# A change to a kernel

A Trainium2 kernel in raw Bass. Each change is traced through the code before it is run; then its result is given, and at the end why.

## The inputs

From the reference program:

~~~python
D_MODEL = 2048
BATCH = 1
SEQ = 256
DEPTH = 2
DEC_BATCH = 8
DEC_SEQ = 8
PAST_LEN = 2048
PAGE_SIZE = 128
N_A = DEPTH // 2
N_B = DEPTH - N_A
CONV_CH = D_MODEL
CONV_W = 3
N_HEADS = 16
N_KV = 4
GRP = N_HEADS // N_KV
HEAD_DIM = D_MODEL // N_HEADS
N_BRANCH = 3
BLK = 64
N_SEL = 16
WINDOW = 512
Q_BLK = 64
ROPE_THETA = 10000.0
EPS = 1e-6
NEG = -1e30
FORCE = 1e3
kernel_name = 'yoco_shortconv_nsa_step'
_drawn_inputs = setup_inputs
def setup_inputs(seed: int = 0) -> dict:
    key = jax.random.key(seed)
    ks = jax.random.split(key, 18)
    n_pages = PAST_LEN // PAGE_SIZE
    n_used = DEC_BATCH * n_pages
    n_pool = n_used + max(1, n_used // 4)
    win_buf = min(WINDOW, PAST_LEN)
    HD = N_HEADS * HEAD_DIM
    def nrm(k, shape, scale=1.0):
        return jax.random.normal(k, shape, jnp.float32) * scale
    return {
        'x_prompt': nrm(ks[0], (BATCH, SEQ, D_MODEL)),
        'x_sample': nrm(ks[1], (DEC_BATCH, DEC_SEQ, D_MODEL)),
        'state_conv': nrm(ks[2], (N_A, DEC_BATCH, CONV_W - 1, CONV_CH)),
        'cache_kv': nrm(ks[3], (n_pool, PAGE_SIZE, 4, N_KV, HEAD_DIM)),
        'state_win': nrm(ks[4], (DEC_BATCH, win_buf, 2, N_KV, HEAD_DIM)),
        'page_table': jax.random.permutation(ks[5], n_pool)[:n_used].reshape(DEC_BATCH, n_pages).astype(jnp.int32),
        'g_a': 1.0 + nrm(ks[6], (N_A, D_MODEL), 0.02),
        'w_in_a': nrm(ks[7], (N_A, D_MODEL, 4 * CONV_CH), D_MODEL ** -0.5),
        'conv_w': nrm(ks[8], (N_A, CONV_W, CONV_CH), CONV_W ** -0.5),
        'w_out_a': nrm(ks[9], (N_A, CONV_CH, D_MODEL), CONV_CH ** -0.5),
        'g_kv': 1.0 + nrm(ks[10], (D_MODEL,), 0.02),
        'w_kv': nrm(ks[11], (D_MODEL, N_BRANCH * 2 * N_KV * HEAD_DIM), D_MODEL ** -0.5),
        'g_k': 1.0 + nrm(ks[12], (N_BRANCH, HEAD_DIM), 0.02),
        'w_cmp': (1.0 + nrm(ks[13], (BLK, 2, N_KV), 0.1)) / BLK,
        'g_b': 1.0 + nrm(ks[14], (N_B, D_MODEL), 0.02),
        'w_qz': nrm(ks[15], (N_B, D_MODEL, 4 * HD + N_BRANCH * N_HEADS), D_MODEL ** -0.5),
        'g_q': 1.0 + nrm(ks[16], (N_B, HEAD_DIM), 0.02),
        'w_out_b': nrm(ks[17], (N_B, HD, D_MODEL), HD ** -0.5),
    }
def setup_inputs(seed=0):
    import zlib
    import numpy as np
    out = dict(_drawn_inputs(seed))
    spreads = {}
    factors = {'cache_kv': 3.613, 'g_kv': 2.858, 'g_k': 4.137, 'w_cmp': 8.0, 'g_b': 8.0, 'g_q': 8.0}
    for name, (base, spread) in spreads.items():
        noise = np.random.default_rng([zlib.crc32(name.encode()), seed]).standard_normal(out[name].shape)
        drawn = base * np.exp(spread * noise) if base else spread * noise
        out[name] = __import__('jax').numpy.asarray(drawn.astype(out[name].dtype))
    for name, factor in factors.items():
        out[name] = (out[name] * factor).astype(out[name].dtype)
    return out
~~~

## The kernel

This version passes the check below. Parts that the changes do not touch are left out, as marked.

~~~python
from contextlib import ExitStack
import numpy as np
import concourse.bass as bass
import concourse.mybir as mybir
F32 = mybir.dt.float32
FR = mybir.dt.float32r
BF16 = mybir.dt.bfloat16
I32 = mybir.dt.int32
ACT = mybir.ActivationFunctionType
ALU = mybir.AluOpType
AX = mybir.AxisListType
P = 128
D = 2048
KT = D // P
NP = 256
B, T = 8, 8
NS = B * T
NT = NP + NS
H, G = 16, 4
HD = 128
PAST, PAGE, BLK, WIN = 2048, 128, 64, 512
N_SEL = 16
NPG = PAST // PAGE
NBK = PAST // BLK
PBK = NP // BLK
MID = NBK - 2
# ... lines 27 to 33 left out
WSZ = KT // 4 * UNIT
GK = 2
GSZ = GK * UNIT
GPS = WSZ // GSZ
HS = 4
# ... lines 39 to 47 left out
class Chain:
    def __init__(self, eng, sem):
        self.eng, self.sem, self.base, self.n = eng, sem, 0, 0
    def __call__(self, ins):
        self.n += 1
        ins.then_inc(self.sem, 1)
        self.eng.wait_ge(self.sem, self.base + self.n)
    def enter(self, i, per):
        self.start, self.per = self.base + self.n, per
        self.base, self.n = i * per + self.start, 0
# ... lines 58 to 72 stand in the diff
    (x_prompt, x_sample, state_conv, cache_kv, state_win, page_table, g_a, w_in_a, conv_w, w_out_a,
     g_kv, w_kv, g_k, w_cmp, g_b, w_qz, g_q, w_out_b) = ins
    y_p, y_s, conv_p, conv_s, rows_p, rows_s, win_p, win_s = outs
    gates_dram, x1_dram = scratch
    with ExitStack() as ctx:
        def sem(name):
            return ctx.enter_context(nc.semaphore(name))
        ps = ctx.enter_context(nc.psum_tensor("ps", [P, 8, 512], F32))
        def sb(name, *shape, dt=F32):
            return ctx.enter_context(nc.sbuf_tensor(name, [P, *shape], dt))
        ident, ones, group, causal = (sb(n, P) for n in ("ident", "ones", "group", "causal"))
# ... lines 84 to 101 left out
        big = sb("big", BIG)
# ... lines 103 to 117 left out
        Sp = wring[:, WSZ:WSZ + 2048].rearrange("p (q a k) -> p q a k", q=2, a=4)
# ... lines 119 to 127 left out
        kTs = keep.take(2, G, NT)
# ... lines 129 to 161 left out
        zS = main.take(3, H, NS)
        oS = main.take(3, B, H * T)
        LATE = main.at
        KTb = main.take(G, 512)
# ... lines 166 to 172 stand in the diff
        ezm = main.take(2, NT)
        zgP = main.take(3, 2, NP)
        vst = main.take(2, 2, HD)
        pvst = main.take(HD)
        qst = main.take(2, NP)
        qSb = main.take(H * T)
        vcst, kcst = main.take(HD), main.take(P)
        msb = main.take(P)
        pcm, psc, bmask = main.take(P), main.take(NBK), main.take(NBK)
        pcT = main.take(H * T)
# ... lines 183 to 185 left out
        otmp = main.take(2, NP)
# ... lines 187 to 192 left out
        WN, SL, SN = WIN, WIN + NS, WIN + NS + PAST
# ... lines 194 to 204 left out
        hi_out, split_out, hn_raw, hn_hid = sem("hi_out"), sem("split_out"), sem("hn_raw"), sem("hn_hid")
        z_full = [sem(f"z_full{s}") for s in range(ZS)]
        v_full, v_used = [sem(f"v_full{s}") for s in range(VS)], sem("v_used")
        pg_full, pg_used = [sem(f"pg_full{s}") for s in range(CS)], sem("pg_used")
        c_out, h_used, e_out, zc_used, b_used, y_out = (sem(n) for n in (
            "c_out", "h_used", "e_out", "zc_used", "b_used", "y_out"))
        kc_out, vc_out = sem("kc_out"), sem("vc_out")
        kct_full, kct_out = sem("kct_full"), sem("kct_out")
        cs_full, cs_out = sem("cs_full"), sem("cs_out")
        x1_out = sem("x1_out")
        dchain, achain = sem("dchain"), sem("achain")
        cs_store, x1_store, kv_store, wcopy = (sem(n) for n in ("cs_store", "x1_store", "kv_store", "wcopy"))
        sqr_out, hs_full, hv_out, hsd_out, kn_out, rope_out, kcp_out = (sem(n) for n in (
            "sqr_out", "hs_full", "hv_out", "hsd_out", "kn_out", "rope_out", "kcp_out"))
        kt_full, kt_out, vt_out = sem("kt_full"), sem("kt_out"), sem("vt_out")
        pc_full, pc_out, pv_full, pv_out, vts_out = (sem(n) for n in ("pc_full", "pc_out", "pv_full", "pv_out", "vts_out"))
        wg_in, wg_out, g_full, ge_out, gd_out, gates_out = (sem(n) for n in ("wg_in", "wg_out", "g_full", "ge_out", "gd_out", "gates_out"))
        gb_full, gb_used = sem("gb_full"), sem("gb_used")
# ... lines 223 to 229 stand in the diff
        x1_back = sem("x1_back")
        ots_out, x2_out, y_full, y_free = sem("ots_out"), sem("x2_out"), sem("y_full"), sem("y_free")
        y_stored = [sem("y_stored0"), sem("y_stored1")]
        U_MIX, U_KV, U_QUERY, U_OUT = 64, 80, 104, 120
        G_Z = U_OUT * HALF
        ZG = 3 * KT // GK
        G_OUT = G_Z + B * ZG
        HDALL = H * HD
        def wload(sp, w, half, col, use, n):
            col = sp.snap(col)
            for q in range(2):
# ... lines 241 to 243 left out
                sp.dma_start(slot[s], w[row:row + D // 4, bass.ds(col, UNIT)]
                             .rearrange("(k p) c -> p k c", p=P)).then_inc(w_full[s], 16)
        def empty_t(eng, copy, n, i):
# ... lines 247 to 253 stand in the diff
                ins = copy(KTb[:, g, :], ps[:, bank, :])
            elif kind in ("probs_win", "probs_sel"):
                ins = copy(PT[c % 2], four)
# ... lines 257 to 278 left out
        def _(sp):
# ... lines 280 to 337 left out
            def zload(i, use):
                u, kk, s = use // 8, use % 8, use % ZS
                col = sp.snap(i * UNIT + (1 + u) * HDALL)
                sp.wait_ge(split_out, i * ZG + (G_Z + WS * GPS - ZS + use + 1))
                sp.dma_start(zslot[s], w_qz[0, kk * GK * P:(kk + 1) * GK * P, bass.ds(col, UNIT)]
                             .rearrange("(k p) c -> p k c", p=P)).then_inc(z_full[s], 16)
            def page_of(i, j):
                return sp.value_load(ptab[0:1, bass.ds(i * NPG + j, 1)], min_val=0, max_val=cache_kv.shape[0] - 1)
            def vload(i, use, first, window, chunk, part, which, pages=None):
                s = use % VS
                if first and s == 0:
                    sp.wait_ge(split_out, WS * GPS + G_Z)
                if first and s == 1:
                    sp.wait_ge(wg_out, 2)
                if first and s == VS - 1:
                    sp.wait_ge(x1_store, 16)
                    sp.wait_ge(hn_out, PIECES * NORM_B)
                srcs = []
                for k in range(2):
                    j = 4 * chunk + 2 * part + k
                    if window:
                        src = state_win[bass.ds(i, 1), j * P:(j + 1) * P, which].rearrange("o l g d -> (o l) (g d)")
                    else:
                        src = cache_kv[bass.ds(pages[j], 1), :, 2 + which].rearrange("o l g d -> (o l) (g d)")
                    srcs.append(src)
                sp.wait_ge(v_used, i * V_USES + use + 1)
                for k in range(2):
                    sp.dma_start(vslot[s][:, k, :], srcs[k]).then_inc(v_full[s], 16)
            def gload(i, u):
                row = sp.snap(i * 2 + u * H)
                if u or not isinstance(i, int):
                    sp.wait_ge(gb_used, i * 3 + u)
                sp.dma_start(gbc, gates_dram[bass.ds(row, 2), :].rearrange("(o h) t -> o h t", o=1)
# ... lines 371 to 399 stand in the diff
            def out_load(i, n, first):
                if first and n == 2:
                    sp.wait_ge(ots_out, 4)
                    sp.dma_start(xT, x1_dram.rearrange("p (k t) -> p k t", k=KT)).then_inc(x1_back, 16)
                for q in range(2):
# ... lines 405 to 407 left out
                    elif first and n == 0:
                        sp.wait_ge(t_full, (B - 1) * NTU + NTU - 1)
# ... lines 410 to 423 left out
        def _(pool):
            pool.sem_inc(split_out, WS * GPS)
            pool.sem_inc(w_used, HS)
# ... lines 427 to 430 left out
            pool.sem_inc(vt_out, 3)
            pool.sem_inc(v_used, VS)
# ... lines 433 to 439 stand in the diff
                pool.wait_ge(hi_out, g + 1)
                nc.gpsimd.tensor_tensor(w_lo[:, h], raw, as_f32(w_hi[:, h]), ALU.subtract).then_inc(split_out, 1)
            def split(g, raw, h):
                pool.wait_ge(w_used, g + 1)
                pool.sem_inc(wait_carrier, 1)
                nc.gpsimd.tensor_scalar(w_hi[:, h], raw, 1.0, 0.0, ALU.mult, ALU.add).then_inc(hi_out, 1)
# ... lines 446 to 454 left out
            def zsplit(i, n):
                pool.wait_ge(z_full[n % ZS], i * (16 * ZG // ZS) + 16 * (n // ZS + 1))
                split(i * ZG + (G_Z + n), zslot[n % ZS], n % HS)
            def stage_sample(i):
                nc.gpsimd.tensor_copy(vcst, vcN[:, bass.ds(i, 1)].rearrange("p o d -> p (o d)")).then_inc(st_sample, 1)
                nc.gpsimd.tensor_copy(kcst, kcT[:, bass.ds(i, 1)].rearrange("p o n -> p (o n)")).then_inc(st_sample, 1)
                nc.gpsimd.tensor_copy(qSb, qS[:, bass.ds(i, 1), :].rearrange("p o c -> p (o c)")).then_inc(st_sample, 1)
            def step(i, more):
                pool.wait_ge(m_full, i * NMU + 1)
                nc.gpsimd.tensor_copy(qst, qP[:, bass.ds(i * 2, 2), :]).then_inc(st_prompt, 1)
# ... lines 465 to 476 stand in the diff
            for n in range(HS):
                zsplit(0, n)
            pool.wait_ge(rope_out, 15)
# ... lines 480 to 482 left out
            pool.wait_ge(gates_out, 16)
# ... lines 484 to 492 left out
        def _(pe):
            def mm(out, lhsT, rhs, start=True, stop=True, **kw):
                return nc.tensor.matmul(out, lhsT, rhs, start=start, stop=stop, **kw)
            def tr(out, in_):
                n = in_.shape[0]
                return nc.tensor.transpose(out, in_, ident[0:n, 0:n])
# ... lines 499 to 528 left out
            def half_unit(g0, bank, half, filled=0, aside=None):
                for g in range(HALF):
# ... lines 531 to 533 left out
                    for t in range(2):
                        for k in range(GK):
                            kt = half * 8 + g * GK + k
# ... lines 537 to 592 left out
            with pe.Fori(0, 3) as i:
                for n in range(8):
# ... lines 595 to 602 left out
                    else:
# ... lines 604 to 607 left out
                        for g in range(HALF):
                            split_wait(i * 32 + ((U_KV + n) * HALF + g))
                            for tt, (t0, nt) in enumerate(TOK):
                                for k in range(GK):
                                    kt = half * 8 + g * GK + k
# ... lines 613 to 654 left out
            with pe.Fori(0, B) as i:
                t_at = [0]
                def t_bank(known_free=False):
                    n = t_at[0]
                    t_at[0] += 1
                    if not known_free:
                        pe.wait_ge(t_free, i * NTU + n + 1)
                    return 4 + n % 2
                def t_emptied(kind, c, g):
                    pe.wait_ge(t_free, i * NTU + T_USES.index((kind, c, g)) + 3)
                def m_bank(n):
                    pe.wait_ge(m_free, i * NMU + n)
# ... lines 667 to 673 stand in the diff
                            kt = kk * GK + k
                            last = products(ps[:, 2 * (u % 2) + t, 0:NT], granule(part, k, slice(t * P, (t + 1) * P)),
                                            (hn_hi[:, kt, :], hn_lo[:, kt, :]), kt == 0, kt == KT - 1)
                    last.then_inc(w_used, 1)
                def keys(c, g):
                    for h in range(2):
                        use = KEY_USE[c] + h
                        if g == 0:
                            pe.wait_ge(v_full[use % VS], i * (32 * V_USES // VS) + 32 * (use // VS + 1))
                    bank = t_bank()
                    for p in range(4):
                        last = tr(ps[:, bank, p * P:(p + 1) * P], vslot[(KEY_USE[c] + p // 2) % VS][:, p % 2, g * HD:(g + 1) * HD])
                        if g == G - 1 and p == 1:
                            last.then_inc(v_used, 1)
                    last.then_inc(t_full, 1)
                def scores(c):
                    pe.wait_ge(s_free, i * NSU + c + 1)
                    for g in range(G):
                        t_emptied("keys", c, g)
                        last = mm(ps[32 * g:32 * g + 32, 6, :], qSb[:, 32 * g:32 * g + 32], KTb[:, g, :])
                        if g == 0:
                            last.then_inc(v_used, 1)
                    last.then_inc(s_full, 1)
                def pv(use, probs, start, last_chunk=False):
                    for p in range(4):
                        s = (use + p // 2) % VS
                        if p == 3 and last_chunk:
                            t_emptied("probs_new", 0, 0)
                        if p % 2 == 0:
                            pe.wait_ge(v_full[s], i * (32 * V_USES // VS) + 32 * ((use + p // 2) // VS + 1))
                        for g in range(G):
                            last = mm(ps[32 * g:32 * g + 32, 7, 0:HD], probs[:, p, 32 * g:32 * g + 32],
                                      vslot[s][:, p % 2, g * HD:(g + 1) * HD], start=start and p == 0, stop=False, skip_group_check=True)
                        if p % 2 == 1:
                            last.then_inc(v_used, 1)
                def pv_new(br):
                    for g in range(G):
                        last = mm(ps[32 * g:32 * g + 32, 7, 0:HD], PTn[0:NS, br, 32 * g:32 * g + 32],
                                  vts[0:NS, br, 2, g * HD:(g + 1) * HD], start=False, stop=True, skip_group_check=True)
                    last.then_inc(m_full, 1)
                def prompt_scores(qt, t):
                    pe.wait_ge(s_free, i * NSU + CHUNKS + qt * 2 + t + 1)
                    nk = (qt + 1) * P
                    for br in range(2):
# ... lines 718 to 769 stand in the diff
                    for t in range(2):
# ... lines 771 to 829 stand in the diff
            last.then_inc(os_full, 1)
            def turn(u):
# ... lines 832 to 849 left out
        def _(dve):
            v = nc.vector
            link = Chain(dve, dchain)
# ... lines 853 to 953 left out
            def head_norm(q, gain, outs_, before):
# ... lines 955 to 960 left out
                two = lambda a: a.unsqueeze(1).to_broadcast([a.shape[0], 2, NT])
# ... lines 962 to 1007 left out
            with dve.Fori(0, B) as i:
                link.enter(i, PER_MAIN)
                st = lambda a, n=1: stat[:, a:a + n]
                def m_copy(n, out, in_):
                    dve.wait_ge(m_full, i * NMU + n + 1)
                    v.tensor_copy(out, in_).then_inc(m_free, 1)
                    dve.wait_ge(m_free, i * NMU + n + 1)
# ... lines 1015 to 1017 left out
                def normalise(a, probs):
                    link(v.reciprocal(st(a + 2), st(a + 1)))
                    return v.tensor_scalar(probs, probs, st(a + 2), None, ALU.mult)
                def output(n, br, total):
                    link(v.reciprocal(total, total))
# ... lines 1023 to 1038 stand in the diff
                    v.tensor_tensor(S[:, SL + lo * BLK:SL + (lo + 8) * BLK].rearrange("p (n l) -> p n l", l=BLK),
                                    ps[:, 6, :].rearrange("p (n l) -> p n l", l=BLK),
                                    bmask[:, lo:lo + 8].unsqueeze(2).to_broadcast([P, 8, BLK]), ALU.add).then_inc(s_free, 1)
                    dve.wait_ge(s_free, i * NSU + c + 2)
                    end = lo * BLK + 8 * BLK + (NS if c == 4 else 0)
                    link(v.tensor_reduce(st(SMAX + c - 1), S[:, SL + lo * BLK:SL + end], AX.X, ALU.max))
                dve.wait_ge(m_full, i * NMU + 1 + 1)
                nm = newmask[:, bass.ds(i, 1), :].rearrange("p o s -> p (o s)")
                v.tensor_tensor(msb, ps[:, 7, 0:P], own[:], ALU.add)
                v.tensor_tensor(S[:, WN:WN + NS], ps[:, 7, P:P + NS], nm, ALU.add)
                v.tensor_tensor(S[:, SN:SN + NS], ps[:, 7, P + NS:P + 2 * NS], nm, ALU.add).then_inc(m_free, 1)
                dve.wait_ge(m_free, i * NMU + 1 + 1)
# ... lines 1051 to 1064 stand in the diff
                link(v.tensor_tensor(eq, s_i, s_j, ALU.is_equal))
                link(v.tensor_tensor(eq, eq, tri[:], ALU.mult))
                link(v.tensor_tensor(gt, gt, eq, ALU.add))
                v.memset(bmask[:, 0:1], 0.0)
                v.memset(bmask[:, NBK - 1:NBK], 0.0)
                link(v.tensor_reduce(bmask[:, 1:1 + MID], gt, AX.X, ALU.add))
# ... lines 1071 to 1083 stand in the diff
                    s_wait(CHUNKS + 2 * qt + t)
                    bank = ps[:, 6, :].rearrange("p (a k) -> p a k", a=2)
                    if qt:
                        v.tensor_copy(Sp[:, qt, 2 * t:2 * t + 2, 0:P], bank[:, :, 0:P])
                    v.tensor_tensor(Sp[:, qt, 2 * t:2 * t + 2, qt * P:(qt + 1) * P], bank[:, :, qt * P:(qt + 1) * P],
                                    causal[:].unsqueeze(1).to_broadcast([P, 2, P]), ALU.add).then_inc(s_free, 1)
                def prompt_max(qt):
                    dve.wait_ge(s_free, i * NSU + CHUNKS + 2 * qt + 3)
                    link(v.tensor_reduce(st(16 + 4 * qt, 4), Sp[:, qt, :, 0:(qt + 1) * P], AX.X, ALU.max, negate=True))
                    v.tensor_scalar(st(16 + 4 * qt, 4), st(16 + 4 * qt, 4), SCALE, None, ALU.mult).then_inc(pexp_in, 1)
                def prompt_scale(qt):
                    dve.wait_ge(pexp_out, i * 3 + qt + 1)
                    link(v.reciprocal(st(32 + 4 * qt, 4), st(24 + 4 * qt, 4)))
                    a = Sp[:, qt, :, 0:(qt + 1) * P]
                    v.tensor_tensor(a, a, st(32 + 4 * qt, 4).unsqueeze(2).to_broadcast([P, 4, (qt + 1) * P]), ALU.mult).then_inc(pp_ready, 1)
                dve.wait_ge(m_full, i * NMU + 7 + 1)
# ... lines 1100 to 1102 left out
                v.tensor_tensor(pcs4, ps[:, 7, 0:4 * PBK].rearrange("p (q t n) -> p q t n", q=2, t=2), mask(pcmask), ALU.add).then_inc(m_free, 1)
                dve.wait_ge(m_free, i * NMU + 7 + 1)
# ... lines 1105 to 1113 left out
                prompt_scale(1)
                dve.wait_ge(pexp_out, i * 3 + 3)
                link(v.tensor_reduce(st(44, 4), pcs, AX.X, ALU.add))
# ... lines 1117 to 1135 stand in the diff
                for br in range(3):
                    for hb in range(2):
                        bs = slice(4 * hb, 4 * hb + 4)
                        o = oS[:, 0, bs, cols] if br == 0 else ps[:, 4 + 2 * (br - 1) + hb, :].rearrange("p (b c) -> p b c", b=4)[:, :, cols]
# ... lines 1140 to 1144 left out
                v.tensor_tensor(oTs[:, heads], oTs[:, heads], oadd[:, heads], ALU.add).then_inc(ots_out, 1)
# ... lines 1146 to 1158 left out
        def _(act):
            s = nc.scalar
            link = Chain(act, achain)
# ... lines 1162 to 1263 left out
            for br in range(3):
                for c, src in ((0, kto), (1, vto)):
# ... lines 1266 to 1270 left out
                    else:
                        dp = win_p[0, :, c].rearrange("(t p) g d -> p t (g d)", p=P)
                        act.dma_start(dp, src[:, br, 0:2, :]).then_inc(kv_store, 16)
                        act.dma_start(win_s[:, WIN - T:WIN, c].rearrange("b t g d -> b t (g d)"), src[0:NS, br, 2, :]).then_inc(kv_store, 16)
            for i in range(2):
                at, last = U_QUERY * HALF, i == 1
                lead_w(i, at, HS, 12)
                if i == 0:
                    act.wait_ge(gd_out, 1)
                    act.dma_start(gates_dram, gd[0:GATES]).then_inc(gates_out, 16)
# ... lines 1281 to 1286 left out
            act.wait_ge(rope_out, 15)
            act.wait_ge(gates_out, 16)
            act.wait_ge(x1_store, 16)
            act.wait_ge(vts_out, 2)
            with act.Fori(0, B) as i:
# ... lines 1292 to 1304 stand in the diff
                        x = Sp[:, qt, a, 0:(qt + 1) * P]
# ... lines 1306 to 1338 stand in the diff
                    if g % GPS == 0:
                        act.wait_ge(w_full[g // GPS % WS], 16 * ((G_Z + g) // (WS * GPS) + 1))
                    act.wait_ge(w_used, G_OUT + g + 1)
                    s.copy(w_hi[:, g % HS], slot[g // GPS % WS][:, g % GPS * GK:(g % GPS + 1) * GK, :]).then_inc(hi_out, 1)
            lead(GATED, gated, lambda q: (ots_out, q // 2 + 1), lambda q: lead_out(q, q + 1) if q < HS else None)
            done = HS
            for n in range(8):
# ... lines 1346 to 1352 left out
                s.copy(ysb[n % 2][0:NS, 2, :], ps[0:NS, Y_BANK + 2 * (n % 2) + 1, 0:UNIT]).then_inc(y_free, 1)
# ... lines 1354 to 1407 left out
~~~

## The check

Each version is built for the chip and then run in the instruction-level simulator with its race detector on. The run must end, and the outputs must be finite and agree with the reference within bounds. A version can fail by a data race, a semaphore race, a deadlock, NaN or inf, wrong values, a read of memory that it has not written, or a refusal by the build. The simulator fills memory that was never written with NaN and refuses most reads of bytes that still belong to an earlier tile.

## Change 1, to the kernel above

~~~diff
--- before.py
+++ after.py
@@ -58,15 +58,15 @@
     def leave(self, trips):
         assert self.n == self.per, (self.n, self.per)
         self.base, self.n = self.start + trips * self.per, 0
-T_USES = ([("keys", c, g) for c in range(2) for g in range(G)] + [("probs_win", 0, 0)]
-          + [("keys", c, g) for c in range(2, 5) for g in range(G)]
+T_USES = ([("keys", c, g) for c in range(2) for g in range(G)] + [("keys", 2, 0), ("keys", 2, 1), ("probs_win", 0, 0)]
+          + [("keys", c, g) for c in range(2, 5) for g in range(G) if (c, g) not in ((2, 0), (2, 1))]
           + [("probs_sel", c, 0) for c in range(4)] + [("probs_new", 0, 0)]
           + [("prompt", c, 0) for c in range(3)] + [("prompt_cmp", 0, 0)])
 NTU = len(T_USES)
 assert NTU % 2 == 0
 CHUNKS = 1 + PAST // 512
-NSU = CHUNKS + 4
-NMU = 11
+NSU = CHUNKS + 5
+NMU = 10
 KEY_USE = (0, 2, 4, 8, 10)
 VWIN_USE, VSEL_USE, V_USES = 6, 12, 20
 def build(nc, ins, consts, outs, scratch):
@@ -166,7 +166,7 @@
         Pp = KTb.rearrange("p g k -> p (g k)")[:, 0:4 * 384].rearrange("p (a q) -> p a q", a=4)
         S = main.take(WIN + NS + PAST + NS)
         PT = [main.take(4, P) for _ in range(2)]
-        gt, eq = (PT[n].rearrange("p a b -> p (a b)")[:, 0:MID * MID // 2].bitcast(BF16)
+        gt, eq = (S[:, WIN + NS + 512 * (2 + n):WIN + NS + 512 * (2 + n) + MID * MID // 2].bitcast(BF16)
                   .rearrange("p (j i) -> p j i", i=MID) for n in range(2))
         PTn = main.take(2, P)
         gbc = main.take(2, NT)
@@ -223,7 +223,7 @@
         st_sample, st_prompt = sem("st_sample"), sem("st_prompt")
         t_full, t_free = sem("t_full"), sem("t_free")
         s_full, s_free, m_full, m_free = sem("s_full"), sem("s_free"), sem("m_full"), sem("m_free")
-        ze_out, zu_free = sem("ze_out"), sem("zu_free")
+        ze_out, zg_out = sem("ze_out"), sem("zg_out")
         cexp_in, cexp_out, wexp_in, wexp_out, sexp_in, sexp_out, pexp_in, pexp_out = (sem(n) for n in (
             "cexp_in", "cexp_out", "wexp_in", "wexp_out", "sexp_in", "sexp_out", "pexp_in", "pexp_out"))
         p_ready, rank_out, pp_ready, os_full = sem("p_ready"), sem("rank_out"), sem("pp_ready"), sem("os_full")
@@ -247,7 +247,9 @@
             kind, c, g = T_USES[n]
             bank = 4 + n % 2
             if kind == "keys":
-                eng.wait_ge(*((s_full, i * NSU + c) if c else (m_full, i * NMU + 1)))
+                eng.wait_ge(s_full, i * NSU + c + 1)
+                if c == 0:
+                    eng.wait_ge(m_full, i * NMU + 1)
             eng.wait_ge(t_full, i * NTU + n + 1)
             four = ps[:, bank, :].rearrange("p (a q) -> p a q", a=4)
             if kind == "keys":
@@ -371,29 +373,48 @@
                              .to_broadcast([P, 2, NT])).then_inc(gb_full, 16)
             def main_step(i, first):
                 pages = {}
-                for c in range(CHUNKS):
-                    for part in range(2):
-                        vload(i, KEY_USE[c] + part, first, c == 0, max(c - 1, 0), part, 0, pages)
-                        if c < CHUNKS - 1:
-                            for j in range(2):
-                                pages[4 * c + 2 * part + j] = page_of(i, 4 * c + 2 * part + j)
-                        zload(i, 4 * c + 2 * part)
-                        zload(i, 4 * c + 2 * part + 1)
-                    if c == 2:
-                        for part in range(2):
-                            vload(i, VWIN_USE + part, first, True, 0, part, 1)
-                    if c == 2:
-                        if first:
-                            sp.wait_ge(gates_out, 16)
-                        gload(i, 0)
-                    if c == 3:
-                        gload(i, 1)
-                for n in range(8):
-                    if n < 4:
-                        zload(i, 20 + n)
-                    if n == 4:
-                        gload(i, 2)
+                def key_pages(c, part):
+                    vload(i, KEY_USE[c] + part, first, c == 0, max(c - 1, 0), part, 0, pages)
+                    if c < CHUNKS - 1:
+                        for j in range(2):
+                            pages[4 * c + 2 * part + j] = page_of(i, 4 * c + 2 * part + j)
+                def sel_pages(n):
                     vload(i, VSEL_USE + n, False, False, n // 2, n % 2, 1, pages)
+                def zloads(lo, hi):
+                    for n in range(lo, hi):
+                        zload(i, n)
+                for n in range(5):
+                    key_pages(n // 2, n % 2)
+                    zload(i, n)
+                zload(i, 5)
+                key_pages(2, 1)
+                vload(i, VWIN_USE, first, True, 0, 0, 1)
+                zloads(6, 8)
+                if first:
+                    sp.wait_ge(gates_out, 16)
+                gload(i, 0)
+                vload(i, VWIN_USE + 1, first, True, 0, 1, 1)
+                key_pages(3, 0)
+                zloads(8, 10)
+                key_pages(3, 1)
+                key_pages(4, 0)
+                key_pages(4, 1)
+                sel_pages(0)
+                zloads(10, 12)
+                sel_pages(1)
+                sel_pages(2)
+                zloads(12, 14)
+                sel_pages(3)
+                sel_pages(4)
+                gload(i, 1)
+                zloads(14, 16)
+                sel_pages(5)
+                sel_pages(6)
+                zloads(16, 18)
+                sel_pages(7)
+                zloads(18, 22)
+                gload(i, 2)
+                zloads(22, 24)
             main_step(0, True)
             with sp.Fori(1, B) as i:
                 main_step(i, False)
@@ -433,7 +454,7 @@
             pool.sem_inc(t_free, 2)
             pool.sem_inc(s_free, 1)
             pool.sem_inc(m_free, 1)
-            for count in (zc_used, b_used, kc_out, vc_out, kct_out, zu_free, m_full, kcp_out, kt_full, h_used, y_out, rope_out):
+            for count in (zc_used, b_used, kc_out, vc_out, kct_out, ze_out, zg_out, s_full, m_full, kcp_out, kt_full, h_used, y_out, rope_out):
                 pool.sem_inc(count, 1)
             nc.gpsimd.memset(w8[:], 0.0).then_inc(w2_zero, 1)
             def rest_of(g, raw, h):
@@ -465,12 +486,10 @@
                 for br in range(2):
                     nc.gpsimd.tensor_copy(vst[:, br], vts[:, br, 0:2, bass.ds(i // 2 * HD, HD)]).then_inc(st_prompt, 1)
                 nc.gpsimd.tensor_copy(pvst[0:PBK, :], pcV[0:PBK, bass.ds(i // 2, 1), :].rearrange("p o d -> p (o d)")).then_inc(st_prompt, 1)
-                for n in range(HS, 20):
-                    zsplit(i, n)
-                for n in range(20, ZG):
+                for n in range(HS, ZG):
                     zsplit(i, n)
                 if more:
-                    pool.wait_ge(s_full, i * NSU + CHUNKS)
+                    pool.wait_ge(s_full, i * NSU + CHUNKS + 1)
                     stage_sample(i + 1)
                     for n in range(ZG, ZG + HS):
                         zsplit(i, n)
@@ -667,7 +686,7 @@
                 def z_part(part):
                     u, kk = part // 8, part % 8
                     if kk == 0:
-                        pe.wait_ge(zu_free, i * 3 + (1 if u == 2 else 0) + 1)
+                        pe.wait_ge(ze_out, i * 3 + (1 if u == 2 else 0) + 1)
                     split_wait(i * ZG + (G_Z + part))
                     for t in range(2):
                         for k in range(GK):
@@ -718,52 +737,87 @@
                         last = mm(ps[:, 6, br * 256:br * 256 + nk], qst[:, t, qt * P:(qt + 1) * P],
                                   kTs[:, br, bass.ds(i // 2, 1), 0:nk].rearrange("p o k -> p (o k)"))
                     last.then_inc(s_full, 1)
-                for g in range(G):
-                    keys(0, g)
-                    z_part(g)
-                    if g == 0:
-                        m_bank(1)
-                        pe.wait_ge(st_sample, i * 3 + 3)
-                        mm(ps[:, 7, 0:P], qSb, kcst)
-                        for gg in range(G):
-                            q = qSb[:, 32 * gg:32 * gg + 32]
-                            mm(ps[32 * gg:32 * gg + 32, 7, P:P + NS], q, kTs[:, 1, gg, NP:NT])
-                            last = mm(ps[32 * gg:32 * gg + 32, 7, P + NS:P + 2 * NS], q, kTs[:, 0, gg, NP:NT])
-                        last.then_inc(m_full, 1)
-                    if g == 1:
-                        m_bank(2)
-                        pe.wait_ge(p_ready, i + 1)
-                        for gg in range(G):
-                            last = mm(ps[:, 7, 0:NBK], group[:], pcm[:, gg * NBK:(gg + 1) * NBK], start=gg == 0, stop=gg == G - 1)
-                        last.then_inc(m_full, 1)
-                    if g == 2:
-                        m_bank(3)
-                        tr(ps[:, 7, 0:P], pcm).then_inc(m_full, 1)
+                def key_pair(c, g):
+                    keys(c, g)
+                    keys(c, g + 1)
+                def cmp_scores():
+                    m_bank(1)
+                    pe.wait_ge(st_sample, i * 3 + 3)
+                    mm(ps[:, 7, 0:P], qSb, kcst)
+                    for gg in range(G):
+                        q = qSb[:, 32 * gg:32 * gg + 32]
+                        mm(ps[32 * gg:32 * gg + 32, 7, P:P + NS], q, kTs[:, 1, gg, NP:NT])
+                        last = mm(ps[32 * gg:32 * gg + 32, 7, P + NS:P + 2 * NS], q, kTs[:, 0, gg, NP:NT])
+                    last.then_inc(m_full, 1)
+                def group_sums():
+                    m_bank(2)
+                    pe.wait_ge(p_ready, i + 1)
+                    for gg in range(G):
+                        last = mm(ps[:, 7, 0:NBK], group[:], pcm[:, gg * NBK:(gg + 1) * NBK], start=gg == 0, stop=gg == G - 1)
+                    last.then_inc(m_full, 1)
+                def turn_win():
+                    pe.wait_ge(wexp_out, i + 1)
+                    bank = t_bank()
+                    for p in range(4):
+                        last = tr(ps[:, bank, p * P:(p + 1) * P], S[:, p * P:(p + 1) * P])
+                    last.then_inc(t_full, 1)
+                def turn_sel(c):
+                    pe.wait_ge(sexp_out, i * 5 + (c + 1 if c < 3 else 5))
+                    bank = t_bank()
+                    for p in range(4):
+                        last = tr(ps[:, bank, p * P:(p + 1) * P], S[:, SL + (4 * c + p) * P:SL + (4 * c + p + 1) * P])
+                    last.then_inc(t_full, 1)
+                def pv_sel(c):
+                    if c == 0:
+                        m_bank(8)
+                    t_emptied("probs_sel", c, 0)
+                    pv(VSEL_USE + 2 * c, PT[c % 2], c == 0, c == 3)
+                def turn_prompt(kt, qt):
+                    pe.wait_ge(pp_ready, i * 3 + qt + 1)
+                    bank = t_bank()
+                    for a in range(4):
+                        last = tr(ps[:, bank, a * P:(a + 1) * P], Sp[:, qt, a, kt * P:(kt + 1) * P])
+                    last.then_inc(t_full, 1)
+                def prompt_out(br):
+                    for t in range(2):
+                        a = 2 * t + br
+                        mm(ps[:, 7 - br, t * NP:(t + 1) * NP], vst[:, br, 0, :], Pp[:, a, 0:NP], stop=False, skip_group_check=True)
+                        last = mm(ps[:, 7 - br, t * NP + P:(t + 1) * NP], vst[:, br, 1, :], Pp[:, a, NP:NP + P], start=False, skip_group_check=True)
+                    return last
+                key_pair(0, 0)
+                z_part(0)
+                cmp_scores()
+                key_pair(0, 2)
+                z_part(1)
                 pe.wait_ge(pv_out, 1)
                 scores(0)
+                key_pair(1, 0)
+                z_part(2)
+                group_sums()
+                key_pair(1, 2)
+                z_part(3)
+                m_bank(3)
+                tr(ps[:, 7, 0:P], pcm).then_inc(m_full, 1)
+                scores(1)
+                key_pair(2, 0)
+                z_part(4)
+                turn_win()
                 m_bank(4)
                 mm(ps[:, 7, 0:P], vcst, pcT).then_inc(m_full, 1)
-                for g in range(G):
-                    keys(1, g)
-                    z_part(4 + g)
-                scores(1)
-                pe.wait_ge(wexp_out, i + 1)
+                key_pair(2, 2)
+                z_part(5)
                 m_bank(5)
-                bank = t_bank()
-                for p in range(4):
-                    last = tr(ps[:, bank, p * P:(p + 1) * P], S[:, p * P:(p + 1) * P])
-                last.then_inc(t_full, 1)
                 tr(ps[0:NS, 7, 0:P], S[:, WN:WN + NS]).then_inc(m_full, 1)
-                for c in range(2, CHUNKS):
-                    for g in range(G):
-                        keys(c, g)
-                        z_part(4 * c + g)
+                scores(2)
+                m_bank(6)
+                t_emptied("probs_win", 0, 0)
+                pv(VWIN_USE, PT[0], True)
+                pv_new(1)
+                for c in (3, 4):
+                    for h in range(2):
+                        key_pair(c, 2 * h)
+                        z_part(2 * c + h)
                     scores(c)
-                    if c == 2:
-                        m_bank(6)
-                        t_emptied("probs_win", 0, 0)
-                        pv(VWIN_USE, PT[0], True)
-                        pv_new(1)
                 pe.wait_ge(st_prompt, i * 4 + 4)
                 m_bank(7)
                 for qt in range(2):
@@ -771,59 +825,59 @@
                         last = mm(ps[:, 7, (qt * 2 + t) * PBK:(qt * 2 + t + 1) * PBK], qst[:, t, qt * P:(qt + 1) * P],
                                   pcK[:, bass.ds(i // 2, 1), :].rearrange("p o n -> p (o n)"))
                 last.then_inc(m_full, 1)
-                for n in range(2):
-                    z_part(20 + n)
-                    prompt_scores(0, n)
-                for c in range(5):
-                    if c < 4:
-                        pe.wait_ge(sexp_out, i * 5 + (c + 1 if c < 3 else 5))
-                    bank = t_bank(c == 4)
-                    if c < 4:
-                        for p in range(4):
-                            last = tr(ps[:, bank, p * P:(p + 1) * P], S[:, SL + (4 * c + p) * P:SL + (4 * c + p + 1) * P])
-                    else:
-                        last = tr(ps[0:NS, bank, 0:P], S[:, SN:SN + NS])
-                    last.then_inc(t_full, 1)
-                    if c < 2:
-                        z_part(22 + c)
-                        prompt_scores(1, c)
-                    if c == 0:
-                        m_bank(8)
-                    if c >= 1:
-                        t_emptied("probs_sel", c - 1, 0)
-                        pv(VSEL_USE + 2 * (c - 1), PT[(c - 1) % 2], c == 1, c == 4)
+                z_part(10)
+                z_part(11)
+                prompt_scores(0, 0)
+                turn_sel(0)
+                z_part(12)
+                prompt_scores(0, 1)
+                turn_sel(1)
+                pv_sel(0)
+                z_part(13)
+                prompt_scores(1, 0)
+                turn_sel(2)
+                pv_sel(1)
+                z_part(14)
+                prompt_scores(1, 1)
+                z_part(15)
+                turn_sel(3)
+                pv_sel(2)
+                z_part(16)
+                bank = t_bank()
+                tr(ps[0:NS, bank, 0:P], S[:, SN:SN + NS]).then_inc(t_full, 1)
+                z_part(17)
+                pv_sel(3)
                 pv_new(0)
-                for c, (kt, qt) in enumerate(((0, 0), (0, 1), (1, 1))):
-                    pe.wait_ge(pp_ready, i * 3 + qt + 1)
-                    bank = t_bank()
-                    for a in range(4):
-                        last = tr(ps[:, bank, a * P:(a + 1) * P], Sp[:, qt, a, kt * P:(kt + 1) * P])
-                    last.then_inc(t_full, 1)
+                z_part(18)
+                turn_prompt(0, 0)
+                turn_prompt(0, 1)
+                z_part(19)
+                turn_prompt(1, 1)
                 pe.wait_ge(pp_ready, i * 3 + 3)
                 bank = t_bank()
                 for t in range(2):
                     for qt in range(2):
                         last = tr(ps[0:PBK, bank, (t * 2 + qt) * P:(t * 2 + qt + 1) * P], pcs[:, qt * 2 + t, :])
                 last.then_inc(t_full, 1)
-                for br in range(2):
-                    if br == 0:
-                        m_bank(9)
-                        t_emptied("prompt", 2, 0)
-                    else:
-                        pe.wait_ge(s_free, i * NSU + NSU + 1)
-                    for t in range(2):
-                        a = 2 * t + br
-                        mm(ps[:, 7 - br, t * NP:(t + 1) * NP], vst[:, br, 0, :], Pp[:, a, 0:NP], stop=False, skip_group_check=True)
-                        last = mm(ps[:, 7 - br, t * NP + P:(t + 1) * NP], vst[:, br, 1, :], Pp[:, a, NP:NP + P], start=False, skip_group_check=True)
-                    last.then_inc(m_full, 1)
+                z_part(20)
+                z_part(21)
+                m_bank(9)
+                t_emptied("prompt", 2, 0)
+                prompt_out(0).then_inc(m_full, 1)
+                z_part(22)
+                z_part(23)
                 m_bank(10)
                 t_emptied("prompt_cmp", 0, 0)
                 for t in range(2):
                     last = mm(ps[:, 7, t * NP:(t + 1) * NP], pvst[0:PBK, :], pcTp[0:PBK, t, :])
                 last.then_inc(m_full, 1)
+                pe.wait_ge(s_free, i * NSU + NSU)
+                prompt_out(1).then_inc(s_full, 1)
                 assert t_at[0] == NTU
             pe.wait_ge(m_free, B * NMU + 1)
-            pe.wait_ge(zu_free, B * 3 + 1)
+            pe.wait_ge(s_free, B * NSU + 1)
+            pe.wait_ge(ze_out, B * 3 + 1)
+            pe.wait_ge(zg_out, B * 3 + 1)
             for br in (1, 2):
                 for b in range(B):
                     last = tr(ps[:, 4 + 2 * (br - 1) + b // 4, b % 4 * P:(b % 4 + 1) * P], oS[:, br, b, :])
@@ -1023,16 +1077,16 @@
                     dve.wait_ge(m_full, i * NMU + n + 1)
                     v.tensor_scalar(oS[:, br, bass.ds(i, 1), :].rearrange("p o c -> p (o c)"), ps[:, 7, 0:HD], total, None, ALU.mult).then_inc(m_free, 1)
                 def z_unit(u):
-                    dve.wait_ge(ze_out, i * 3 + u + 1)
+                    dve.wait_ge(ze_out, i * 3 + u + 2)
                     dve.wait_ge(gb_full, i * 48 + 16 * (u + 1))
                     v.scalar_tensor_tensor(out=ezm, in0=ezm, scalar=1.0, in1=gbc, op0=ALU.add, op1=ALU.mult).then_inc(gb_used, 1)
                     dve.wait_ge(gb_used, i * 3 + u + 1)
                     link(v.reciprocal(ezm, ezm))
-                    bank = 2 * (u % 2)
-                    v.tensor_tensor(zgP[:, u], ezm[:, :, 0:NP], ps[:, bank:bank + 2, 0:NP], ALU.mult)
-                    v.tensor_tensor(zS[:, u, bass.ds(i * 2, 2), :], ezm[:, :, NP:NT], ps[:, bank:bank + 2, NP:NT], ALU.mult).then_inc(zu_free, 1)
+                    zs = zS[:, u, bass.ds(i * 2, 2), :]
+                    v.tensor_tensor(zgP[:, u], zgP[:, u], ezm[:, :, 0:NP], ALU.mult)
+                    v.tensor_tensor(zs, zs, ezm[:, :, NP:NT], ALU.mult).then_inc(zg_out, 1)
                 def s_wait(n):
-                    dve.wait_ge(s_full, i * NSU + n + 1)
+                    dve.wait_ge(s_full, i * NSU + n + 2)
                 def sel_scores(c):
                     s_wait(c)
                     lo = 8 * (c - 1)
@@ -1051,14 +1105,13 @@
                 negmax(0, msb).then_inc(cexp_in, 1)
                 dve.wait_ge(cexp_out, i + 1)
                 normalise(0, pcm).then_inc(p_ready, 1)
-                m_copy(2, psc, ps[:, 7, 0:NBK])
-                m_copy(3, pcT, ps[:, 7, 0:P])
                 s_wait(0)
                 v.tensor_tensor(S[:, 0:T], ps[:, 6, 0:T], winmask[:], ALU.add)
                 v.tensor_copy(S[:, T:WIN], ps[:, 6, T:WIN]).then_inc(s_free, 1)
                 dve.wait_ge(s_free, i * NSU + 2)
-                m_copy(4, oS[:, 0, bass.ds(i, 1), :].rearrange("p o c -> p (o c)"), ps[:, 7, 0:H * T])
                 negmax(3, S[:, 0:WIN + NS]).then_inc(wexp_in, 1)
+                m_copy(2, psc, ps[:, 7, 0:NBK])
+                m_copy(3, pcT, ps[:, 7, 0:P])
                 s_i = psc[:, 1:1 + MID].unsqueeze(1).to_broadcast([P, MID, MID])
                 s_j = psc[:, 1:1 + MID].unsqueeze(2).to_broadcast([P, MID, MID])
                 v.tensor_tensor(gt, s_i, s_j, ALU.is_gt)
@@ -1071,13 +1124,13 @@
                 v.tensor_scalar(bmask[:, 1:1 + MID], bmask[:, 1:1 + MID], float(KEEP), NEG, ALU.is_ge, ALU.mult).then_inc(rank_out, 1)
                 dve.wait_ge(rank_out, i + 1)
                 sel_scores(1)
+                m_copy(4, oS[:, 0, bass.ds(i, 1), :].rearrange("p o c -> p (o c)"), ps[:, 7, 0:H * T])
                 m_copy(5, PTn[0:NS, 1, :], ps[0:NS, 7, 0:P])
-                z_unit(0)
                 sel_scores(2)
                 dve.wait_ge(wexp_out, i + 1)
                 output(6, 2, st(4))
                 sel_scores(3)
-                z_unit(1)
+                z_unit(0)
                 sel_scores(4)
                 negmax(6, st(SMAX, 4)).then_inc(sexp_in, 1)
                 def prompt_scores(qt, t):
@@ -1117,19 +1170,28 @@
                 link(v.reciprocal(st(48, 4), st(44, 4)))
                 link(v.tensor_tensor(pcs, pcs, four(st(48, 4)), ALU.mult))
                 v.tensor_tensor(pcs4, pcs4, mask(pckeep), ALU.mult).then_inc(pp_ready, 1)
-                z_unit(2)
+                z_unit(1)
                 dve.wait_ge(sexp_out, i * 5 + 5)
                 link(v.tensor_reduce(st(7), st(SSUM, 5), AX.X, ALU.add))
                 output(8, 1, st(7))
                 o = qP[:, bass.ds(i * 2, 2), :]
-                for n, br in ((9, 1), (10, 2), (11, 0)):
-                    dve.wait_ge(m_full, i * NMU + n + 1)
-                    pso = ps[:, 6 if n == 10 else 7, :].rearrange("p (t q) -> p t q", t=2)
-                    v.tensor_tensor(o if n == 9 else otmp, zgP[:, br], pso, ALU.mult).then_inc(m_free, 1)
-                    dve.wait_ge(m_free, i * NMU + n + 1)
-                    if n > 9:
-                        link(v.tensor_tensor(o, o, otmp, ALU.add))
+                two = lambda bank: ps[:, bank, :].rearrange("p (t q) -> p t q", t=2)
+                dve.wait_ge(zg_out, i * 3 + 2 + 1)
+                dve.wait_ge(m_full, i * NMU + 9 + 1)
+                v.tensor_tensor(o, zgP[:, 1], two(7), ALU.mult).then_inc(m_free, 1)
+                dve.wait_ge(m_free, i * NMU + 9 + 1)
+                dve.wait_ge(m_full, i * NMU + 10 + 1)
+                v.tensor_tensor(otmp, zgP[:, 0], two(7), ALU.mult).then_inc(m_free, 1)
+                dve.wait_ge(m_free, i * NMU + 10 + 1)
+                link(v.tensor_tensor(o, o, otmp, ALU.add))
+                z_unit(2)
+                dve.wait_ge(zg_out, i * 3 + 3 + 1)
+                s_wait(NSU - 1)
+                v.tensor_tensor(otmp, zgP[:, 2], two(6), ALU.mult).then_inc(s_free, 1)
+                dve.wait_ge(s_free, i * NSU + NSU + 1)
+                link(v.tensor_tensor(o, o, otmp, ALU.add))
             link.leave(B)
+            dve.wait_ge(zg_out, B * 3 + 1)
             dve.wait_ge(os_full, 1)
             def gate(q):
                 heads, cols = slice(4 * q, 4 * q + 4), slice(4 * q * T, (4 * q + 4) * T)
@@ -1292,13 +1354,14 @@
                 st = lambda a, n=1: stat[:, a:a + n]
                 def empty(lo, hi):
                     for n in range(lo, hi):
-                        if T_USES[n][0] == "probs_win":
-                            act.wait_ge(rank_out, i + 1)
                         empty_t(act, s.copy, n, i)
                 def exp_z(u):
                     act.wait_ge(w_used, i * ZG + (HS + G_Z + 8 * u + 8))
-                    act.wait_ge(zu_free, i * 3 + u + 1)
-                    s.activation(ezm, ps[:, 2 * (u % 2):2 * (u % 2) + 2, 0:NT], ACT.Exp, scale=-1.0).then_inc(ze_out, 1)
+                    act.wait_ge(zg_out, i * 3 + u + 1)
+                    z = ps[:, 2 * (u % 2):2 * (u % 2) + 2]
+                    s.activation(ezm, z[:, :, 0:NT], ACT.Exp, scale=-1.0)
+                    s.copy(zgP[:, u], z[:, :, 0:NP])
+                    s.copy(zS[:, u, bass.ds(i * 2, 2), :], z[:, :, NP:NT]).then_inc(ze_out, 1)
                 def exp_prompt(qt, lo=0, hi=4):
                     act.wait_ge(pexp_in, i * 3 + qt + 1)
                     for a in range(lo, hi):
@@ -1306,33 +1369,31 @@
                         ins = s.activation(x, x, ACT.Exp, bias=st(16 + 4 * qt + a), scale=SCALE, accum_out=st(24 + 4 * qt + a))
                     if hi == 4:
                         ins.then_inc(pexp_out, 1)
-                empty(0, 1)
+                empty(0, 4)
                 act.wait_ge(cexp_in, i + 1)
                 s.activation(pcm, msb, ACT.Exp, bias=st(0), scale=SCALE, accum_out=st(1)).then_inc(cexp_out, 1)
-                empty(1, 5)
+                empty(4, 8)
                 act.wait_ge(wexp_in, i + 1)
                 s.activation(S[:, 0:WIN + NS], S[:, 0:WIN + NS], ACT.Exp, bias=st(3), scale=SCALE, accum_out=st(4)).then_inc(wexp_out, 1)
-                empty(5, 9)
+                empty(8, 17)
                 exp_z(0)
-                empty(9, 17)
-                exp_z(1)
                 empty(17, 21)
                 act.wait_ge(sexp_in, i + 1)
                 for c in range(5):
                     x = S[:, SL + c * 512:min(SL + (c + 1) * 512, SN + NS)]
                     s.activation(x, x, ACT.Exp, bias=st(6), scale=SCALE, accum_out=st(SSUM + c)).then_inc(sexp_out, 1)
-                empty(21, 22)
+                empty(21, 23)
                 exp_prompt(0)
-                empty(22, 23)
-                exp_prompt(1, 0, 2)
                 empty(23, 24)
-                exp_prompt(1, 2, 4)
-                exp_z(2)
+                exp_z(1)
                 empty(24, 25)
+                exp_prompt(1)
                 act.wait_ge(pexp_in, i * 3 + 3)
                 s.activation(pcs, pcs, ACT.Exp, scale=SCALE).then_inc(pexp_out, 1)
                 empty(25, NTU)
+                exp_z(2)
             act.wait_ge(m_free, B * NMU + 1)
+            act.wait_ge(s_free, B * NSU + 1)
             act.wait_ge(w_used, HS + G_OUT)
             def lead_out(lo, hi):
                 for g in range(lo, hi):
~~~

### Trace

1. The diff in its order.
 - `T_USES`: two keys of chunk 2 move before `probs_win`. NSU goes from 9 to 10 and NMU from 11 to 10.
 - `gt`, `eq`: move from PT[0], PT[1] into S.
 - Semaphores: `zu_free` is gone and `zg_out` is new. `ze_out` and `s_full` gain a seed of 1.
 - `empty_t`: keys wait on `s_full`, and also on `m_full` for c=0.
 - SP: new order of page, z and gate loads.
 - Pool: one zsplit loop and a new `s_full` threshold.
 - PE: new order; `prompt_out(1)` moves last and signals `s_full`.
 - DVE: z_unit multiplies in SBUF, the m_copies move, and the final sum is reordered.
 - ACT: copies z out of PSUM, with new empty ranges.

2. T slots. The list is keys0 0-3, keys1 4-7, keys(2,0),(2,1) 8-9, win 10, keys(2,2),(2,3) 11-12, keys3 13-16, keys4 17-20, sel 21-24, new 25, prompt 26-28, cmp 29, so NTU=30. PE issues `turn_win` after `key_pair(2, 0)` and before `key_pair(2, 2)`, which is slot 10. The ACT ranges 0-4, 4-8, 8-17, 17-21, 21-23, 23-24, 24-25, 25-30 cover each slot once.

3. m counts. The incs are cmp_scores 1, group_sums 2, tr pcm 3, vcst 4, WN 5, pv_new(1) 6, pcs 7, pv_new(0) 8, prompt_out(0) 9, cmp 10. DVE releases the same ten in that order. Seed 1 matches `m_bank(n)` at i*10+n and the readers at i*10+n+1.

4. s counts. There are five scores, four prompt scores and `prompt_out(1)`, ten in all. `s_wait(n)` is i*10+n+2 with seed 1. `prompt_out(1)` waits `s_free` i*10+10, which is the nine earlier reads plus the seed. For i=0 the wait `s_full` >= 1 can only be met by Pool's seed, because PE's first inc needs the emptied keys. The counts hold.

5. Do `gt` and `eq` in S collide? gt takes words 1600-2050 and eq 2112-2562, which are chunks 3 and 4. `sel_scores(3)` and `sel_scores(4)` write there after `rank_out`. The previous trip's transposes of these words come before `pv_new(0)`, and DVE waited for that in `output(8, 1, st(7))`. ACT's window exp touches only 0-576. No collision.

6. PT without the `rank_out` wait. PT[0] is written for win, sel0 and sel2. sel0's t_full comes from `turn_sel(0)`, issued after the win pv; sel2's comes after `pv_sel(0)`; sel3's after `pv_sel(1)`. The Trainium skill's tensor engine page says matmuls start and complete in program order, so each t_full also covers those reads.

7. The z path. Units 0 and 2 use banks 0-1, unit 1 uses banks 2-3. PE waits `ze_out` i*3+1 for units 0 and 1 and i*3+2 for unit 2, so ACT has read the bank. ACT waits `zg_out` i*3+u+1 before it rewrites ezm. Could ACT overwrite zgP while DVE reads it? Slices 0 and 1 are read before `z_unit(2)`, whose inc `exp_z(0)` of the next trip needs. Slice 2 is read before DVE's final `s_free` wait, and the next `exp_z(2)` needs the later `z_unit(1)`. Both close. DVE link counts are unchanged: one per z_unit and two in the sum.

8. SP order. The v uses go 0,1,2,3,4,5,6,7,8,...,19, matching PE's v_used order. Is there a cycle? A zload of part k needs the split of part k-ZS, which needs PE part k-ZS-4. Even at ZS=2, z12 needs part 6 (v up to 9, issued) and z22 needs part 16 (v up to 17, issued). At VS=4, v12 needs v8 freed (z6 is loaded) and v16 needs v12 freed (z12 is loaded). VS and ZS are in lines left out, but no cycle shows at these small values.

9. PE against ACT at the end. `pv_sel(3)` needs slot 25 emptied, and that follows `exp_prompt(1)` and the pcs exp. Their inputs are `prompt_scores(1, 1)` and m 7, both earlier in PE. `exp_z(1)` needs part 15, issued before `turn_sel(3)`. No deadlock shows.

10. Who protects the operands of the moved `prompt_out(1)`? It reads `vst[:, 1, 0, :]`, `vst[:, 1, 1, :]` and Pp. Pp aliases KTb, and ACT's c=0 empties now wait `s_full` i*NSU+1, which includes this product. For vst the writer is Pool's `step`: `pool.wait_ge(m_full, i * NMU + 1)`, the qst copy, then `nc.gpsimd.tensor_copy(vst[:, br], ...)` for br 0 and 1. No other wait stands between them.

11. With numbers, for trip 1: Pool waits `m_full` >= 11, the seed plus trip 0's ten. The tenth is the compressed product. PE trip 0 ends with:
 `last.then_inc(m_full, 1)` (value 11)
 `pe.wait_ge(s_free, i * NSU + NSU)`
 `prompt_out(1).then_inc(s_full, 1)`.
 So value 11 is reached before the four matmuls that read vst[:, 1]. In the old order branch 1 was product 10 and the compressed product 11, so the same form of wait covered both reads.

12. Does another Pool wait cover it? Before step 1, Pool waits `s_full` >= CHUNKS+1 = 6, which is only scores(4) of trip 0. The lead splits `for n in range(ZG, ZG + HS)` wait on `w_used` up to z_part(23), issued before the compressed product. The zsplits of step 1 come after the vst copies. PE signals `prompt_out(1)` only on `s_full`, at 11, and Pool does not wait for that value before the copy. DVE's `m_free` and `s_free` do not reach Pool here. The engines' loops show no barrier, and the Trainium skill's overview calls the engines unsynchronised apart from semaphores.

13. The copy of vst[:, 1] in trip i+1 and PE's read in trip i are therefore unordered. The vts head index i//2 is the same in trips 0 and 1, so the bytes agree there, but write and read still overlap without an edge. From trip 1 to 2 the head changes. The qst copy and the vst[:, 0] copy come first and may delay the write, but delay is not order. pvst is safe (product 10) and qst is safe (its readers precede product 9).

14. Remaining places. After the loop PE waits `m_free`, `s_free`, `ze_out` and `zg_out`, so banks 0-7 are free. `stage_sample` rewrites qSb after scores(4), its last reader. The last trip has no later vst copy.

15. Ranking: the one fault found is the write-after-read on vst[:, 1] between Pool and PE, first possible between trips 0 and 1 and present on every schedule as a missing edge. Counts, slots and load order hold, so the run should reach it. The forecast is a data race report.

Verdict before the run: it fails with a data race (chance of passing: 5 in 100).

### Result

The version failed with a data race.

~~~text
RaceCondition: Single-core race (core 0)
WRITE(big) without proper synchronization with prior op READ(big) which is PE instruction #7851, but this WRITE is only synchronized with PE instructions through #7848.
Prior Instruction I-6729 :  PE Matmult out=[dt.float32@ps_set+3328:[[4096, 128], [1, 256]]] in=[dt.float32@big_set+18576:[[30480, 128], [1, 256]], dt.float32@big_set+26512:[[30480, 128], [1, 128]]] start_tensor_calc=True stop_tensor_calc=False tile_size=(128, 128) tile_position=(0, 0) 
Current Instruction I-2906 :  PL TensorCopy out=[dt.float32@big_set+26512:[[30480, 128], [1, 256]]] in=[dt.float32@big_set:R[Pool_tmp_2911][[30480, 128], [512, 2], [1, 128]]]  update:S[st_prompt]++1
~~~

## Trying a fix

Steps 10 to 13 found this fault. PE #7851 is `prompt_out(1)` at t=1, writing ps+3328 in bank 6; Pool's copy of vst[:, 1] at 26512 is ordered only through #7848, the compressed product. Its wait must count `s_full` instead.

~~~diff
--- before.py
+++ after.py
@@ -482,5 +482,5 @@
                 nc.gpsimd.tensor_copy(qSb, qS[:, bass.ds(i, 1), :].rearrange("p o c -> p (o c)")).then_inc(st_sample, 1)
             def step(i, more):
-                pool.wait_ge(m_full, i * NMU + 1)
+                pool.wait_ge(s_full, i * NSU + 1)
                 nc.gpsimd.tensor_copy(qst, qP[:, bass.ds(i * 2, 2), :]).then_inc(st_prompt, 1)
                 for br in range(2):
~~~

`s_full` reaches i*NSU+1 only with the previous trip's `prompt_out(1)`, PE's last product, so qst, vst and pvst are all free. Trip 0 passes on the seed. PE needs nothing from Pool's new step to get there, so no cycle arises. The risk left is a later-trip or after-loop fault, such as output loads whose waits are left out, now that z parts 20 to 23 follow the prompt transposes. Chance of passing: 83 in 100.

The patched version passed the check.

The run confirms that the single wait closes the race and that no other fault stops the check; the patched version was not run on a chip. It cures the fault, and gives up the overlap of `prompt_out(1)` with the copies of qst, `vst[:, 0]` and pvst, whose readers come earlier. Keeping the `m_full` wait where it was and adding the `s_full` wait just before the branch 1 copy would keep part of that overlap (not run). No other printed place shows the same slip.

## Why change 1 failed

A buffer that one engine reads may be overwritten by another only when its last read is ordered before the write, by a wait that covers that read directly or through other waits. The rule comes from the Trainium skill's overview, where engines synchronise only through semaphores, and the message applies it. Before the change both branch products were counted on `m_full` ahead of the compressed one, so Pool's old wait held. A chip could be harmed: from trip 1 to 2 `i // 2` changes, so the matmul could read another head's values (not run).

The trace in hindsight. Steps 10 to 12 decided it and hold. Step 8 rested on trial values for VS and ZS, whose lines are left out. The patched version keeps the SP load order, the move of `gt` and `eq` into S and the z path through SBUF, so the simulator accepts those; that settles nothing about the chip. The trace named no second fault, and the patched version's run showed none.

To carry over. When a change issues a read after the signal that used to cover it, whether or not the reading instruction now signals another semaphore, check every engine that took the old signal as leave to overwrite the operands, not only the engine that reads the result.
